# A change to a kernel

A Trainium2 kernel in Tile for eight cores. Each change is traced through the code before it is run; then its result is given, and at the end why.

## The inputs

From the reference program:

~~~python
D_MODEL = 1024
BATCH = 1
SEQ = 512
DEPTH = 1
D_CONV = 1024
CONV_K = 31
D_RNN = 1280
LRU_HEADS = 16
LRU_BLOCK = D_RNN // LRU_HEADS
LRU_CONV_K = 4
LRU_C = 8.0
D_FF = ((int(math.ceil(8 * D_MODEL / 3)) + 255) // 256) * 256
IN_SPLITS = (2 * D_CONV, D_RNN, D_RNN, D_MODEL, D_MODEL)
D_IN = sum(IN_SPLITS)
EPS = 1e-6
kernel_name = "hybrid_conformer_conv_rglru_gated_block"
_drawn_inputs = setup_float32
def setup_float32(seed: int = 0) -> dict:
    key = jax.random.key(0)
    ks = jax.random.split(key, 32)
    f32 = jnp.float32
    L = DEPTH
    def nrm(k, shape, fan_in, scale=1.0):
        return jax.random.normal(k, shape, f32) * (scale * fan_in ** -0.5)
    def small(k, shape, s=0.02):
        return jax.random.normal(k, shape, f32) * s
    x = jax.random.normal(ks[0], (BATCH, SEQ, D_MODEL), f32)
    a0 = jax.random.uniform(ks[16], (L, D_RNN), f32, 0.9, 0.999)
    lru_lambda = jnp.log(a0) - jnp.log1p(-a0)
    return {
        "x": x,
        "norm1_g": 1.0 + small(ks[1], (L, D_MODEL)),
        "w_in": nrm(ks[2], (L, D_MODEL, D_IN), D_MODEL),
        "b_in": small(ks[3], (L, D_IN)),
        "conv_dw_w": nrm(ks[4], (L, CONV_K, D_CONV), CONV_K),
        "conv_dw_b": small(ks[5], (L, D_CONV)),
        "conv_ln_g": 1.0 + small(ks[6], (L, D_CONV)),
        "conv_ln_b": small(ks[7], (L, D_CONV)),
        "conv_w_out": nrm(ks[8], (L, D_CONV, D_MODEL), D_CONV),
        "conv_b_out": small(ks[9], (L, D_MODEL)),
        "lru_conv_w": nrm(ks[10], (L, LRU_CONV_K, D_RNN), LRU_CONV_K),
        "lru_conv_b": small(ks[11], (L, D_RNN)),
        "lru_wa": nrm(ks[12], (L, LRU_HEADS, LRU_BLOCK, LRU_BLOCK), LRU_BLOCK),
        "lru_ba": small(ks[13], (L, D_RNN)),
        "lru_wx": nrm(ks[14], (L, LRU_HEADS, LRU_BLOCK, LRU_BLOCK), LRU_BLOCK),
        "lru_bx": small(ks[15], (L, D_RNN)),
        "lru_lambda": lru_lambda,
        "lru_w_out": nrm(ks[17], (L, D_RNN, D_MODEL), D_RNN),
        "w_mix_out": nrm(ks[18], (L, D_MODEL, D_MODEL), D_MODEL),
        "norm2_g": 1.0 + small(ks[19], (L, D_MODEL)),
        "ffn_w1": nrm(ks[20], (L, D_MODEL, D_FF), D_MODEL),
        "ffn_w3": nrm(ks[21], (L, D_MODEL, D_FF), D_MODEL),
        "ffn_w2": nrm(ks[22], (L, D_FF, D_MODEL), D_FF),
        "norm_f_g": 1.0 + small(ks[23], (D_MODEL,)),
    }
def setup_float32(seed=0):
    import zlib
    import numpy as np
    out = dict(_drawn_inputs(seed))
    spreads = {}
    factors = {'norm1_g': 5.179,
     'b_in': 2.971,
     'conv_dw_b': 16.362,
     'conv_ln_g': 40.078,
     'conv_ln_b': 42.212,
     'conv_b_out': 30.379,
     'lru_conv_b': 11.073,
     'lru_ba': 41.321,
     'lru_bx': 35.742,
     'norm2_g': 16.303,
     'norm_f_g': 24.489}
    for name, (base, spread) in spreads.items():
        noise = np.random.default_rng([zlib.crc32(name.encode()), seed]).standard_normal(out[name].shape)
        drawn = base * np.exp(spread * noise) if base else spread * noise
        out[name] = __import__('jax').numpy.asarray(drawn.astype(out[name].dtype))
    for name, factor in factors.items():
        out[name] = (out[name] * factor).astype(out[name].dtype)
    return out
def setup_inputs():
    return {k: jnp.asarray(v).astype(jnp.bfloat16) for k, v in setup_float32(0).items()}
~~~

## The kernel

This version passes the check below.

~~~python
from concourse import bass, mybir
from concourse.masks import make_identity
AF = mybir.ActivationFunctionType
ALU = mybir.AluOpType
E = mybir.EngineType
BF = mybir.dt.bfloat16
F32 = mybir.dt.float32
EIGHT = ("core_a", "core_b", "hbm")
GROUPS = [list(range(8))]
EPS = 1e-6
def input_shard_spec():
    return {
        "conv_dw_w": (None, None, EIGHT),
        "conv_dw_b": (None, EIGHT),
        "lru_conv_w": (None, None, EIGHT),
        "lru_conv_b": (None, EIGHT),
        "lru_wa": (None, EIGHT, None, None),
        "lru_wx": (None, EIGHT, None, None),
        "lru_ba": (None, EIGHT),
        "lru_bx": (None, EIGHT),
        "lru_lambda": (None, EIGHT),
        "ffn_w1": (None, None, EIGHT),
        "ffn_w3": (None, None, EIGHT),
        "ffn_w2": (None, EIGHT, None),
    }
def bc(ap, dim, n):
    a = ap.unsqueeze(dim)
    shape = list(a.shape)
    shape[dim] = n
    return a.broadcast_to(shape)
def kernel(tc, ins, outs):
    nc = tc.nc
    out = outs[0]
    from contextlib import ExitStack
    with ExitStack() as es:
        es.enter_context(nc.allow_low_precision("bf16 activations"))
        es.enter_context(nc.allow_non_contiguous_dma("weight slices"))
        es.enter_context(tc.manual_schedule(engines={E.PE, E.Activation, E.DVE, E.Pool, E.SP}))
        P = es.enter_context(tc.sbuf_pool(name="sb", bufs=1))
        PS = es.enter_context(tc.psum_pool(name="ps", bufs=8))
        reuse = dict(hs="junk0", gel0="junk1", gel1="thg", snd_h0="s8a", snd_h1="s8b",
                     xc="x0", xg="a_sb", xn="T0", un="T1", ma="hT3", mb="hT4", squ="u2", sqx="hT6",
                     s1_0="x0", s1_1="x1", s1_2="x2", s3_0="hT0", s3_1="hT1", s3_2="hT2", sl_0="hT3", sl_1="hT4",
                     sl_2="s8a", fT0="a_sb", fT1="u2", fT2="s8b", snd_f0="T0", snd_f1="T1", snd_f2="A0", snd_f3="A1",
                     snd_o0="hT5", snd_o1="hT6", snd_o2="hT0", snd_o3="hT1", jo0="A20", jo1="A21", jo2="hT2", jo3="hT3", th00="x0", th01="x1", th10="x2", th11="x3", tha="y0",
                     snd_g="y1", mw0="junk0", IX0="th00", IX1="th10", mult0="y0m", mult1="y1m", w1_0="y0", mw2="w_gab")
        def sb(shape, dt, name):
            return P.tile(shape, dt, name=name, tag=reuse.get(name, name))
        def ps(shape=(128, 512), dt=F32):
            return PS.tile(list(shape), dt, name="ps", tag="ps")
        def mm(o, l, r, start, stop, **kw):
            nc.tensor.matmul(o, lhsT=l, rhs=r, start=start, stop=stop, skip_group_check=True, **kw)
        rcv_g = sb([128, 8, 2, 64], BF, "rcv_g")
        rcv_h = [sb([80, 8, 64], BF, f"rcv_h{h}") for h in range(2)]
        rcv_u = sb([128, 8, 64], BF, "rcv_u")
        rcv_x = [sb([128, 8, 2, 64], BF, f"rcv_x{i}") for i in range(4)]
        rcv_r = sb([128, 8, 64], F32, "rcv_r")
        NJ = 4
        rcv_f = [sb([128, 1024], BF, f"rcv_f{j}") for j in range(NJ)]
        rcv_o = [sb([128, 1024], BF, f"rcv_o{j}") for j in range(NJ)]
        shared = [rcv_g, *rcv_h, rcv_u, *rcv_x, rcv_r, *rcv_f, *rcv_o]
        cc = es.enter_context(
            tc.collective(replica_groups=GROUPS, shared_outs=[t[:] for t in shared], sems=len(shared))
        )
        nsem = [0]
        def a2a(dst, src):
            s = cc.sems[nsem[0]]
            nsem[0] += 1
            inc = cc.remote_dma_broadcast_einops(dst, src, remote_sem=s, rearrange="R p S f -> S p R f")
            cc.wait_inc(s, inc, acquire=[dst])
        def ag(dst, src):
            s = cc.sems[nsem[0]]
            nsem[0] += 1
            inc = cc.remote_dma_broadcast_einops(dst, src, remote_sem=s, repeat="R p f -> S p R f")
            cc.wait_inc(s, inc, acquire=[dst])
        r1 = sb([8, 128], BF, "r1")
        nc.scalar.dma_start(out=r1[:], in_=ins["norm1_g"][0].rearrange("(k p) -> k p", p=128))
        rA = sb([14, 80], BF, "rA")
        rB = sb([6, 80], BF, "rB")
        rC = sb([34, 128], BF, "rC")
        rD = sb([26, 128], BF, "rD")
        x_sb = [sb([128, 1024], BF, f"x{i}") for i in range(4)]
        for i in range(4):
            nc.sync.dma_start(out=x_sb[i][:], in_=ins["x"][0, i * 128:(i + 1) * 128, :])
        nc.sync.dma_start(out=rA[4:12, :], in_=ins["lru_conv_w"][0].rearrange("k (h p) -> (k h) p", p=80))
        nc.sync.dma_start(out=rA[12:14, :], in_=ins["lru_conv_b"][0].rearrange("(h p) -> h p", p=80))
        pid = nc.sync.partition_id()
        b_in = ins["b_in"]
        for j, c in ((0, 2048), (2, 3328)):
            nc.sync.dma_start(out=rA[j:j + 2, :],
                              in_=b_in[0, bass.ds(pid * 160 + c, 160)].rearrange("(h p) -> h p", p=80))
        epst = sb([128, 1], F32, "epst")
        nc.gpsimd.memset(epst[:], EPS)
        ident = sb([128, 128], BF, "ident")
        make_identity(nc, ident[:])
        U = sb([128, 4, 540], BF, "U")
        nc.gpsimd.memset(U[:, :, 0:32], 0.0)
        zp = [sb([80, 515], BF, f"zp{h}") for h in range(2)]
        for h in range(2):
            nc.gpsimd.memset(zp[h][:, 0:3], 0.0)
        W4 = sb([128, 4, 8], F32, "W4")
        nc.gpsimd.memset(W4[:], 0.0)
        for o, n in ((4, "lru_lambda"), (0, "lru_ba"), (2, "lru_bx")):
            nc.gpsimd.dma_start(out=rB[o:o + 2, :], in_=ins[n][0].rearrange("(h p) -> h p", p=80))
        nc.gpsimd.dma_start(out=rC[0:31, :], in_=ins["conv_dw_w"][0])
        nc.gpsimd.dma_start(out=rC[31:32, :], in_=ins["conv_dw_b"][:, :])
        wab = [sb([80, 2, 80], BF, n) for n in ("lwa", "lwx")]
        for t, n in zip(wab, ("lru_wa", "lru_wx")):
            nc.gpsimd.dma_start(out=t[:], in_=ins[n][0].rearrange("h i j -> i h j"))
        w_in = ins["w_in"][0].rearrange("(k p) c -> p k c", p=128)
        def win(off, per, name, pieces):
            t = sb([128, 8, per], BF, name)
            n = 8 // pieces
            for i in range(pieces):
                nc.sync.dma_start(out=t[:, i * n:(i + 1) * n, :],
                                  in_=w_in[:, i * n:(i + 1) * n, bass.ds(pid * per + off, per)])
            return t
        w_rx = win(2048, 160, "w_rx", 2)
        w_a = win(0, 128, "w_a", 2)
        for j, c in ((32, 0), (33, 1024)):
            nc.sync.dma_start(out=rC[j:j + 1, :], in_=b_in[:, bass.ds(pid * 128 + c, 128)])
        w_g = win(1024, 128, "w_g", 2)
        w_rg = win(3328, 160, "w_rg", 2)
        nc.sync.dma_start(out=rD[0:2, :], in_=b_in[0, bass.ds(pid * 256 + 4608, 256)].rearrange("(b p) -> b p", p=128))
        w_gab = win(4608, 256, "w_gab", 2)
        x_own = sb([64, 1024], BF, "x_own")
        nc.sync.dma_start(out=x_own[:], in_=ins["x"][0, bass.ds(pid * 64, 64), :])
        lw = sb([80, 16, 1024], BF, "lw")
        lwv = ins["lru_w_out"][0].rearrange("(r h p) c -> p h r c", p=80, h=2)
        for h in range(2):
            for i in range(2):
                nc.sync.dma_start(out=lw[:, h * 8 + i * 4:h * 8 + i * 4 + 4, :], in_=lwv[:, h, i * 4:(i + 1) * 4, :])
        bout = sb([1, 1024], BF, "bout")
        nc.sync.dma_start(out=bout[:], in_=ins["conv_b_out"][:, :])
        cw = sb([128, 8, 1024], BF, "cw")
        cwv = ins["conv_w_out"][0].rearrange("(k p) c -> p k c", p=128)
        for i in range(4):
            nc.sync.dma_start(out=cw[:, i * 2:(i + 1) * 2, :], in_=cwv[:, i * 2:(i + 1) * 2, :])
        mwv = ins["w_mix_out"][0].rearrange("(k p) c -> p k c", p=128)
        mwk = [None] * 8
        def load_mix(k, n):
            t = sb([128, n, 1024], BF, f"mw{k}")
            nc.sync.dma_start(out=t[:], in_=mwv[:, k:k + n, :])
            for i in range(n):
                mwk[k + i] = t[:, i, :]
        warm = sb([128, 1], F32, "warm")
        nc.scalar.activation(out=warm[:], in_=epst[:], func=AF.Sqrt)
        ones = sb([128, 128], BF, "ones")
        nc.vector.memset(ones[:], 1.0)
        quad = sb([128, 128], F32, "quad")
        sdel = sb([128, 32], BF, "sdel")
        nc.vector.tensor_tensor(out=sdel[:], in0=ident[:, 0:32], in1=ident[:, 32:64], op=ALU.add)
        for j in (2, 3):
            nc.vector.tensor_tensor(out=sdel[:], in0=sdel[:], in1=ident[:, j * 32:(j + 1) * 32], op=ALU.add)
        sel = sb([128, 32], BF, "sel")
        nc.vector.memset(sel[:, 16:32], 0.0)
        nc.vector.tensor_tensor(out=sel[:, 0:16], in0=sdel[:, 0:16], in1=sdel[:, 16:32], op=ALU.add)
        for q in range(4):
            nc.vector.tensor_copy(out=quad[:, q * 32:(q + 1) * 32], in_=sdel[:])
        def turn(rows, n, w, name):
            t = ps((w, n), BF)
            nc.tensor.transpose(t[:], rows[:], ident[:n, :n])
            c = sb([w, n], F32, name)
            nc.vector.tensor_copy(out=c[:], in_=t[:])
            return c
        ss = [sb([128, 1], F32, f"ss{i}") for i in range(4)]
        rs = [sb([128, 1], F32, f"rs{i}") for i in range(4)]
        dg = [sb([128, 128], BF, f"dg{i}") for i in range(4)]
        junk = [sb([128, 1024], BF, f"junk{i}") for i in range(2)]
        def sq_act(i):
            nc.scalar.activation(out=junk[0][:], in_=x_sb[i][:], func=AF.Square, accum_out=ss[i][:])
        def sq_dve(i):
            nc.vector.scalar_tensor_tensor(out=junk[1][:], in0=x_sb[i][:], scalar=1.0, in1=x_sb[i][:],
                                           op0=ALU.mult, op1=ALU.mult, accum_out=ss[i][:])
        def rsq(i):
            nc.scalar.activation(out=ss[i][:], in_=ss[i][:], func=AF.Sqrt, scale=1.0 / 1024, bias=epst[:])
            nc.vector.reciprocal(out=rs[i][:], in_=ss[i][:])
            nc.vector.tensor_scalar(out=dg[i][:], in0=ident[:], scalar1=rs[i][:], scalar2=None, op0=ALU.mult)
        hT = [sb([128, 512], BF, f"hT{k}") for k in range(8)]
        def turn_x(half):
            tk = [ps() for _ in range(4)]
            for i in range(2):
                for k in range(8):
                    c = k % 2 * 256 + i * 128
                    mm(tk[k // 2][:, c:c + 128], x_sb[half * 2 + i][:, k * 128:(k + 1) * 128],
                       dg[half * 2 + i][:], i == 0 and k % 2 == 0, True)
            return [tk[k // 2][:, k % 2 * 256:k % 2 * 256 + 256] for k in range(8)]
        def evac_x(half, tk, ks):
            for k in ks:
                o = hT[k][:, half * 256:half * 256 + 256]
                if k % 2 == 0:
                    nc.scalar.activation(out=o, in_=tk[k], func=AF.Copy, scale=g1[:, k:k + 1])
                else:
                    nc.vector.tensor_scalar(out=o, in0=tk[k], scalar1=g1[:, k:k + 1], scalar2=None,
                                            op0=ALU.mult)
        def proj(w, c0, m, t=None, ks=range(8), ts=slice(0, 512)):
            t = ps() if t is None else t
            for k in ks:
                mm(t[:m, 0:ts.stop - ts.start], w[:, k, c0:c0 + m], hT[k][:, ts], k == 0, k == 7)
            return t
        g1 = turn(r1, 8, 128, "g1")
        sq_act(0)
        sq_dve(1)
        rsq(0)
        rsq(1)
        sq_act(2)
        tkA = turn_x(0)
        sq_dve(3)
        rsq(2)
        evac_x(0, tkA, (0, 1))
        rsq(3)
        evac_x(0, tkA, range(2, 8))
        tkB = turn_x(1)
        evac_x(1, tkB, range(8))
        cA = turn(rA, 14, 80, "cA")
        d4 = sb([80, 8, 80], BF, "d4")
        nc.gpsimd.tensor_tensor(out=d4[:], in0=bc(ident[:80, :80], 1, 8), in1=bc(cA[:, 4:12], 2, 80), op=ALU.mult)
        for o, n in ((2, "conv_ln_g"), (10, "conv_ln_b"), (18, "norm2_g")):
            nc.gpsimd.dma_start(out=rD[o:o + 8, :], in_=ins[n][0].rearrange("(k p) -> k p", p=128))
        half = (slice(0, 256), slice(256, 512))
        trx = [[ps(), ps()], None]
        for k in range(8):
            for h in range(2):
                proj(w_rx, h * 80, 80, trx[0][h], (k,), half[0])
        cB = turn(rB, 6, 80, "cB")
        trx[1] = [ps(), ps()]
        for k in range(8):
            for h in range(2):
                proj(w_rx, h * 80, 80, trx[1][h], (k,), half[1])
        hb = sb([80, 4], F32, "hb")
        nc.vector.tensor_scalar(out=hb[:], in0=cB[:, 0:4], scalar1=0.5, scalar2=None, op0=ALU.mult)
        sp4 = sb([80, 2], F32, "sp4")
        t1 = sb([80, 2], F32, "t1")
        t2 = sb([80, 2], F32, "t2")
        lam = cB[:, 4:6]
        nc.vector.tensor_scalar(out=t1[:], in0=lam, scalar1=-1.0, scalar2=None, op0=ALU.mult)
        nc.vector.tensor_tensor(out=t1[:], in0=t1[:], in1=lam, op=ALU.min)
        nc.vector.tensor_scalar(out=t2[:], in0=lam, scalar1=-1.0, scalar2=0.0, op0=ALU.mult, op1=ALU.max)
        nc.scalar.activation(out=t1[:], in_=t1[:], func=AF.Exp)
        nc.scalar.activation(out=t1[:], in_=t1[:], func=AF.Ln, bias=1.0)
        nc.scalar.activation(out=warm[:], in_=epst[:], func=AF.Tanh)
        xb = [sb([80, 512], BF, f"xb{h}") for h in range(2)]
        for q in range(2):
            for h in range(2):
                nc.vector.tensor_scalar(out=zp[h][:, 3 + q * 256:259 + q * 256], in0=trx[q][h][:80, 0:256],
                                        scalar1=cA[:, h:h + 1], scalar2=None, op0=ALU.add)
        cC = turn(rC, 34, 128, "cC")
        ta = None
        for q in range(2):
            for h in range(2):
                t = ps()
                for k in range(4):
                    mm(t[:80, 0:256], d4[:, 2 * k + h, :], zp[h][:, k + q * 256:k + q * 256 + 256], k == 0, k == 3)
                nc.vector.tensor_scalar(out=xb[h][:, q * 256:q * 256 + 256], in0=t[:80, 0:256],
                                        scalar1=cA[:, 12 + h:13 + h], scalar2=None, op0=ALU.add)
            if q == 0:
                ta = proj(w_a, 0, 128, None, range(0, 2))
        nc.vector.tensor_tensor(out=sp4[:], in0=t1[:], in1=t2[:], op=ALU.add)
        nc.vector.tensor_scalar(out=sp4[:], in0=sp4[:], scalar1=4.0, scalar2=None, op0=ALU.mult)
        for g in range(4):
            for j in range(4):
                n = 8 if j < 3 else 7
                src = cC[32 * g:32 * (g + 1), (2 - j) % 4:31:4]
                nc.gpsimd.tensor_scalar(out=W4[32 * j:32 * (j + 1), g, 8 - n:8], in0=src[:, 0:n],
                                        scalar1=0.5, scalar2=None, op0=ALU.mult)
        cL = sb([128, 4, 8, 32], BF, "cL")
        nc.gpsimd.tensor_tensor(
            out=cL[:].rearrange("p g i c -> p (g i) c"),
            in0=bc(sdel[:], 1, 32),
            in1=bc(W4[:].rearrange("p g i -> p (g i)"), 2, 32),
            op=ALU.mult,
        )
        hbg = sb([128, 1], F32, "hbg")
        nc.vector.tensor_scalar(out=hbg[:], in0=cC[:, 33:34], scalar1=0.5, scalar2=None, op0=ALU.mult)
        th = [[sb([80, 512], F32, f"th{h}{gi}") for gi in range(2)] for h in range(2)]
        y = [sb([80, 512], F32, f"y{h}") for h in range(2)]
        T = [sb([80, 512], F32, f"T{h}") for h in range(2)]
        A = [sb([80, 512], F32, f"A{h}") for h in range(2)]
        A2 = [sb([80, 512], F32, f"A2{h}") for h in range(2)]
        V = T
        IX = [sb([80, 512], BF, f"IX{h}") for h in range(2)]
        def gates(h):
            for gi in range(2):
                t = ps()
                mm(t[:80, :], wab[gi][:, h, :], xb[h][:], True, True)
                nc.scalar.activation(out=th[h][gi][:], in_=t[:80, :], func=AF.Tanh, scale=0.5,
                                     bias=hb[:, 2 * gi + h:2 * gi + h + 1])
        def decay(h):
            nc.scalar.activation(out=T[h][:], in_=y[h][:], func=AF.Tanh)
            nc.scalar.activation(out=A2[h][:], in_=y[h][:], func=AF.Exp, scale=-2.0)
            nc.scalar.activation(out=A[h][:], in_=y[h][:], func=AF.Exp, scale=-1.0)
        def y_of(h):
            nc.vector.tensor_scalar(out=y[h][:], in0=th[h][0][:], scalar1=1.0, scalar2=sp4[:, h:h + 1], op0=ALU.add,
                                    op1=ALU.mult)
        def ix_of(h):
            nc.vector.scalar_tensor_tensor(out=IX[h][:], in0=th[h][1][:], scalar=1.0, in1=xb[h][:], op0=ALU.add,
                                           op1=ALU.mult)
        def v_of(h):
            nc.vector.scalar_tensor_tensor(out=V[h][:], in0=A2[h][:], scalar=1.0, in1=T[h][:], op0=ALU.add,
                                           op1=ALU.mult)
        gates(0)
        y_of(0)
        proj(w_a, 0, 128, ta, range(2, 8))
        decay(0)
        a_sb = sb([128, 512], BF, "a_sb")
        nc.vector.tensor_scalar(out=a_sb[:], in0=ta[:], scalar1=cC[:, 32:33], scalar2=None, op0=ALU.add)
        gates(1)
        ix_of(0)
        y_of(1)
        tg = proj(w_g, 0, 128)
        thg = sb([128, 512], BF, "thg")
        nc.scalar.activation(out=thg[:], in_=tg[:], func=AF.Tanh, scale=0.5, bias=hbg[:])
        decay(1)
        u2 = sb([128, 512], BF, "u2")
        nc.vector.scalar_tensor_tensor(out=u2[:], in0=thg[:], scalar=1.0, in1=a_sb[:], op0=ALU.add, op1=ALU.mult)
        for g in range(4):
            for j in range(4):
                o = U[32 * j:32 * (j + 1), g, 28 + j:540]
                i_ = u2[32 * g:32 * (g + 1), 0:512 - j]
                (nc.gpsimd if j == 3 else nc.vector).tensor_copy(out=o, in_=i_)
        v_of(0)
        v_of(1)
        mu_ = [sb([80, 512], BF, f"mult{h}") for h in range(2)]
        for h in range(2):
            nc.scalar.activation(out=mu_[h][:], in_=V[h][:], func=AF.Sqrt, scale=0.25)
        ix_of(1)
        hs = sb([80, 2, 512], BF, "hs")
        for h in range(2):
            nc.vector.tensor_tensor(out=IX[h][:], in0=IX[h][:], in1=mu_[h][:], op=ALU.mult)
            nc.vector.tensor_tensor_scan(out=hs[:, h, :], data0=A[h][:], data1=IX[h][:], initial=0.0,
                                         op0=ALU.mult, op1=ALU.add)
        trg = [proj(w_rg, 0, 80), proj(w_rg, 80, 80)]
        cD = turn(rD, 26, 128, "cD")
        hbd = sb([128, 2], F32, "hbd")
        nc.vector.tensor_scalar(out=hbd[:], in0=cD[:, 0:2], scalar1=0.5, scalar2=None, op0=ALU.mult)
        tcv = ps()
        for i in range(8):
            for g in range(4):
                mm(tcv[32 * g:32 * (g + 1), :], cL[:, g, i, :], U[:, g, 4 * i:4 * i + 512], i == 0, i == 7,
                   tile_position=(0, 32 * g))
        snd_u = sb([128, 512], BF, "snd_u")
        nc.scalar.activation(out=snd_u[:], in_=tcv[:], func=AF.Identity, bias=cC[:, 31:32])
        a2a(rcv_u[:], snd_u[:].rearrange("p (s t) -> p s t", s=8))
        for h in range(2):
            gel = sb([80, 512], BF, f"gel{h}")
            nc.scalar.activation(out=gel[:], in_=trg[h][:80, :], func=AF.Gelu_apprx_tanh, bias=cA[:, 2 + h:3 + h])
            snd_h = sb([80, 512], BF, f"snd_h{h}")
            nc.vector.tensor_tensor(out=snd_h[:], in0=hs[:, h, :], in1=gel[:], op=ALU.mult)
            a2a(rcv_h[h][:], snd_h[:].rearrange("p (s t) -> p s t", s=8))
        for k in (0, 2, 4, 6):
            load_mix(k, 2)
        snd_g = sb([128, 8, 2, 64], BF, "snd_g")
        tha = sb([128, 2, 512], BF, "tha")
        def gate_out(gi):
            t = proj(w_gab, gi * 128, 128)
            nc.scalar.activation(out=tha[:, gi, :], in_=t[:], func=AF.Tanh, scale=0.5, bias=hbd[:, gi:gi + 1])
            nc.vector.tensor_scalar(out=snd_g[:, :, gi, :], in0=tha[:, gi, :].rearrange("p (s t) -> p s t", s=8),
                                    scalar1=0.5, scalar2=0.5, op0=ALU.mult, op1=ALU.add)
        gate_out(0)
        f2 = lambda t: t[:].rearrange("p s h t -> p s (h t)")
        gate = rcv_g[:].rearrange("p r b t -> p (r b) t")
        squ = sb([128, 8, 64], BF, "squ")
        nc.vector.tensor_tensor(out=squ[:], in0=rcv_u[:], in1=rcv_u[:], op=ALU.mult)
        ps_mu = ps()
        for r in range(8):
            mm(ps_mu[:, 0:64], ones[:], rcv_u[:, r, :], r == 0, r == 7)
        ps_sq = ps()
        for r in range(8):
            mm(ps_sq[:, 0:64], ones[:], squ[:, r, :], r == 0, r == 7)
        ps_b = ps()
        def lru_out(h):
            for r in range(8):
                for c in range(8):
                    mm(ps_b[:, c * 64:(c + 1) * 64], lw[:, h * 8 + r, c * 128:(c + 1) * 128], rcv_h[h][:, r, :],
                       h == 0 and r == 0 and c == 0, h == 1 and r == 7)
        mu = sb([128, 64], F32, "mu")
        nc.vector.tensor_scalar(out=mu[:], in0=ps_mu[:, 0:64], scalar1=1.0 / 1024, scalar2=None, op0=ALU.mult)
        xc = sb([128, 8, 64], BF, "xc")
        nc.vector.tensor_tensor(out=xc[:], in0=rcv_u[:], in1=bc(mu[:], 1, 8), op=ALU.subtract)
        var = sb([128, 64], F32, "var")
        nc.vector.tensor_tensor(out=mu[:], in0=mu[:], in1=mu[:], op=ALU.mult)
        nc.vector.scalar_tensor_tensor(out=var[:], in0=ps_sq[:, 0:64], scalar=1.0 / 1024, in1=mu[:], op0=ALU.mult,
                                       op1=ALU.subtract)
        nc.vector.tensor_scalar(out=var[:], in0=var[:], scalar1=0.0, scalar2=None, op0=ALU.max)
        nc.scalar.activation(out=var[:], in_=var[:], func=AF.Sqrt, bias=epst[:])
        nc.scalar.activation(out=warm[:], in_=epst[:], func=AF.Silu)
        xg = sb([128, 8, 64], BF, "xg")
        nc.vector.tensor_tensor(out=xg[:], in0=xc[:], in1=bc(cD[:, 2:10], 2, 64), op=ALU.mult)
        rv = sb([128, 64], F32, "rv")
        nc.vector.reciprocal(out=rv[:], in_=var[:])
        gate_out(1)
        a2a(f2(rcv_g), f2(snd_g))
        xn = sb([128, 8, 64], BF, "xn")
        un = sb([128, 8, 64], BF, "un")
        for q in range(2):
            k4 = slice(4 * q, 4 * q + 4)
            nc.vector.tensor_tensor(out=xn[:, k4, :], in0=xg[:, k4, :], in1=bc(rv[:], 1, 4), op=ALU.mult)
            nc.vector.tensor_tensor(out=xn[:, k4, :], in0=xn[:, k4, :], in1=bc(cD[:, 10 + 4 * q:14 + 4 * q], 2, 64),
                                    op=ALU.add)
            nc.scalar.activation(out=un[:, k4, :], in_=xn[:, k4, :], func=AF.Silu)
        FT = ((0, 128), (128, 128), (256, 96))
        w1k, w3k = [], []
        for i in range(2):
            for lst, n, nm in ((w1k, "ffn_w1", "w1"), (w3k, "ffn_w3", "w3")):
                v = ins[n][0].rearrange("(k p) c -> p k c", p=128)
                t = sb([128, 4, 352], BF, f"{nm}_{i}")
                nc.sync.dma_start(out=t[:], in_=v[:, i * 4:(i + 1) * 4, :])
                lst += [t[:, k, :] for k in range(4)]
        w2 = [sb([n, 1024], BF, f"w2_{i}") for i, (o, n) in enumerate(FT)]
        for t, (o, n) in zip(w2, FT):
            nc.sync.dma_start(out=t[:], in_=ins["ffn_w2"][0, o:o + n, :])
        gF = sb([128, 256], BF, "gF")
        for q in range(4):
            nc.sync.dma_start(
                out=gF[q * 32:(q + 1) * 32, :],
                in_=bc(ins["norm_f_g"][q * 256:(q + 1) * 256], 0, 32),
            )
        v3 = lambda t: t[:].rearrange("p (c t) -> p c t", c=8)
        lru_out(0)
        lru_out(1)
        mb = sb([128, 8, 64], BF, "mb")
        nc.vector.tensor_tensor(out=mb[:], in0=v3(ps_b), in1=gate[:, 8:16, :], op=ALU.mult)
        ps_a = ps()
        for c in range(8):
            mm(ps_a[:, c * 64:(c + 1) * 64], bout[:, c * 128:(c + 1) * 128], ones[0:1, 0:64], c == 0, False)
        for q in range(2):
            for k in range(4 * q, 4 * q + 4):
                for c in range(8):
                    mm(ps_a[:, c * 64:(c + 1) * 64], cw[:, k, c * 128:(c + 1) * 128], un[:, k, :], False, k == 7)
        ma = sb([128, 8, 64], BF, "ma")
        for q in range(2):
            k4 = slice(4 * q, 4 * q + 4)
            nc.vector.tensor_tensor(out=ma[:, k4, :], in0=v3(ps_a)[:, k4, :], in1=gate[:, k4, :], op=ALU.mult)
            nc.vector.tensor_tensor(out=ma[:, k4, :], in0=ma[:, k4, :], in1=mb[:, k4, :], op=ALU.add)
        ps_x = [ps() for _ in range(4)]
        for c in range(8):
            mm(ps_x[c // 2][:, c % 2 * 64:c % 2 * 64 + 64], x_own[:, c * 128:(c + 1) * 128], ident[:64, :64], c % 2 == 0,
               False)
        snd_x = [sb([128, 2, 64], BF, f"snd_x{i}") for i in range(4)]
        sqx = sb([128, 8, 64], BF, "sqx")
        for i in range(4):
            for c in range(2):
                for k in range(8):
                    mm(ps_x[i][:, c * 64:(c + 1) * 64], mwk[k][:, (2 * i + c) * 128:(2 * i + c + 1) * 128], ma[:, k, :],
                       False, k == 7)
            xq = ps_x[i][:, 0:128].rearrange("p (c t) -> p c t", c=2)
            nc.vector.tensor_tensor(out=snd_x[i][:], in0=xq, in1=bc(cD[:, 18 + 2 * i:20 + 2 * i], 2, 64), op=ALU.mult)
            ag(rcv_x[i][:].rearrange("p r c t -> p r (c t)"), snd_x[i][:].rearrange("p c t -> p (c t)"))
            nc.scalar.activation(out=sqx[:, 2 * i:2 * i + 2, :], in_=xq, func=AF.Square)
        x2r = sb([128, 8, 80], BF, "x2r")
        nc.gpsimd.memset(x2r[:, :, 64:80], 0.0)
        ps_v = ps()
        for r in range(8):
            mm(ps_v[:, 0:64], ones[:], sqx[:, r, :], r == 0, r == 7)
        rstd = sb([128, 64], F32, "rstd")
        nc.scalar.activation(out=rstd[:], in_=ps_v[:, 0:64], func=AF.Sqrt, scale=1.0 / 1024, bias=epst[:])
        nc.vector.reciprocal(out=rstd[:], in_=rstd[:])
        ag(rcv_r[:], rstd[:])
        for i in range(4):
            nc.scalar.copy(out=x2r[:, 2 * i:2 * i + 2, 0:64], in_=ps_x[i][:, 0:128].rearrange("p (c t) -> p c t", c=2))
        nc.scalar.activation(out=warm[:], in_=epst[:], func=AF.Silu)
        rB_ = rcv_r[:].rearrange("p r t -> p (r t)")
        up = [[ps(), ps()] for _ in FT]
        def ffn_up(fi, cs):
            o, n = FT[fi]
            for w, t in zip((w1k, w3k), up[fi]):
                for c in cs:
                    mm(t[:n, :].rearrange("p (r t) -> p r t", r=8), w[c][:, o:o + n], rcv_x[c // 2][:, :, c % 2, :],
                       c == 0, c == 7)
        for fi in range(3):
            ffn_up(fi, (0, 1))
        fT = []
        for fi, (o, n) in enumerate(FT):
            ffn_up(fi, range(2, 8))
            s1 = sb([n, 512], F32, f"s1_{fi}")
            s3 = sb([n, 512], BF, f"s3_{fi}")
            f = sb([n, 512], BF, f"fT{fi}")
            nc.vector.tensor_tensor(out=s1[:], in0=up[fi][0][:n, :], in1=rB_[:n, :], op=ALU.mult)
            sl = sb([n, 512], BF, f"sl_{fi}")
            nc.scalar.activation(out=sl[:], in_=s1[:], func=AF.Silu)
            nc.vector.tensor_tensor(out=s3[:], in0=up[fi][1][:n, :], in1=rB_[:n, :], op=ALU.mult)
            sjt = lambda t: t[:].rearrange("k (s j t) -> k j s t", s=8, j=NJ)
            nc.vector.tensor_tensor(out=f[:].rearrange("k (j s t) -> k j s t", s=8, j=NJ), in0=sjt(sl), in1=sjt(s3),
                                    op=ALU.mult)
            fT.append(f)
        nc.scalar.activation(out=warm[:], in_=epst[:], func=AF.Sqrt)
        down = {}
        def ffn_down(j, fis):
            if j not in down:
                down[j] = [ps(), ps()]
            for fi in fis:
                w = fT[fi][:, j * 128:(j + 1) * 128]
                for h in range(2):
                    mm(down[j][h][:], w, w2[fi][:, h * 512:(h + 1) * 512], fi == 0, fi == 2)
        def scatter(j):
            sf = sb([128, 1024], BF, f"snd_f{j}")
            nc.scalar.copy(out=sf[:, 0:512], in_=down[j][0][:])
            nc.vector.tensor_copy(out=sf[:, 512:1024], in_=down[j][1][:])
            s = cc.sems[nsem[0]]
            nsem[0] += 1
            inc = cc.remote_dma_broadcast_einops(rcv_f[j][:], sf[:], remote_sem=s, rearrange="R (S p) f -> S (R p) f")
            cc.wait_inc(s, inc, acquire=[rcv_f[j][:]])
        ov = out[0].rearrange("(r j t) c -> j r t c", r=8, j=NJ)
        def finish(j):
            po = pso[j]
            for q in range(4):
                mm(po[32 * q:32 * q + 32], sel[:], rcv_f[j][:, q * 256:(q + 1) * 256], False, True,
                   tile_position=(0, 32 * q))
            jo = sb([128, 256], BF, f"jo{j}")
            so = sb([128, 1], F32, f"so{j}")
            nc.scalar.activation(out=jo[:], in_=po, func=AF.Square, accum_out=so[:])
            pp = ps()
            mm(pp[:, 0:1], quad[:], so[:], True, True)
            ro = sb([128, 1], F32, f"ro{j}")
            nc.scalar.activation(out=ro[:], in_=pp[:, 0:1], func=AF.Sqrt, scale=1.0 / 1024, bias=epst[:])
            nc.vector.reciprocal(out=ro[:], in_=ro[:])
            so_ = sb([128, 256], BF, f"snd_o{j}")
            nc.vector.scalar_tensor_tensor(out=so_[:], in0=po, scalar=ro[:], in1=gF[:], op0=ALU.mult, op1=ALU.mult)
            s = cc.sems[nsem[0]]
            nsem[0] += 1
            inc = 0
            for q in range(4):
                inc += cc.remote_dma_broadcast_einops(rcv_o[j][:, q * 256:(q + 1) * 256], so_[32 * q:32 * q + 16, :],
                                                      remote_sem=s, repeat="R t f -> S (R t) f")
            cc.wait_inc(s, inc, acquire=[rcv_o[j][:]])
            nc.sync.dma_start(out=ov[j], in_=rcv_o[j][:])
        pso = {}
        def residual(j):
            pso[j] = ps()[:, 0:256]
            for c in range(2):
                for q in range(4):
                    mm(pso[j][32 * q:32 * q + 32, c * 128:c * 128 + 128], x2r[:, 2 * q + c, j * 16:j * 16 + 32], ident[:],
                       c == 0, False, tile_position=(0, 32 * q))
        ffn_down(0, (0, 1))
        ffn_down(1, (0,))
        ffn_down(0, (2,))
        scatter(0)
        ffn_down(1, (1, 2))
        scatter(1)
        ffn_down(2, (0, 1, 2))
        scatter(2)
        residual(0)
        residual(1)
        finish(0)
        ffn_down(3, (0, 1, 2))
        scatter(3)
        residual(2)
        residual(3)
        for j in range(1, NJ):
            finish(j)
~~~

## The check

Each version is built for the chip and then run in the instruction-level simulator with its race detector on. The run must end, and the outputs must be finite and agree with the reference within bounds. A version can fail by a data race, a semaphore race, a deadlock, NaN or inf, wrong values, a read of memory that it has not written, or a refusal by the build. The simulator fills memory that was never written with NaN and refuses most reads of bytes that still belong to an earlier tile. Tile gives a tile its slot at its first write; tiles of one tag take their slots in the order in which the code first writes them, while other ready work may be reordered; a deadlock over slots is found when the kernel is built.

## Change 1, to the kernel above

~~~diff
--- before.py
+++ after.py
@@ -42,8 +42,8 @@
                      xc="x0", xg="a_sb", xn="T0", un="T1", ma="hT3", mb="hT4", squ="u2", sqx="hT6",
                      s1_0="x0", s1_1="x1", s1_2="x2", s3_0="hT0", s3_1="hT1", s3_2="hT2", sl_0="hT3", sl_1="hT4",
                      sl_2="s8a", fT0="a_sb", fT1="u2", fT2="s8b", snd_f0="T0", snd_f1="T1", snd_f2="A0", snd_f3="A1",
-                     snd_o0="hT5", snd_o1="hT6", snd_o2="hT0", snd_o3="hT1", jo0="A20", jo1="A21", jo2="hT2", jo3="hT3", th00="x0", th01="x1", th10="x2", th11="x3", tha="y0",
-                     snd_g="y1", mw0="junk0", IX0="th00", IX1="th10", mult0="y0m", mult1="y1m", w1_0="y0", mw2="w_gab")
+                     snd_o0="hT5", snd_o1="hT6", snd_o2="hT0", snd_o3="hT1", jo0="A20", jo1="A21", jo2="hT2", jo3="hT7", th00="x0", th01="x1", th10="x2", th11="x3", tha="y0",
+                     snd_g="y1", mw2="junk0", w2_0="hT3", IX0="th00", IX1="th10", mult0="y0m", mult1="y1m", w1_0="y0")
         def sb(shape, dt, name):
             return P.tile(shape, dt, name=name, tag=reuse.get(name, name))
         def ps(shape=(128, 512), dt=F32):
@@ -143,6 +143,7 @@
             nc.sync.dma_start(out=t[:], in_=mwv[:, k:k + n, :])
             for i in range(n):
                 mwk[k + i] = t[:, i, :]
+        load_mix(0, 2)
         warm = sb([128, 1], F32, "warm")
         nc.scalar.activation(out=warm[:], in_=epst[:], func=AF.Sqrt)
         ones = sb([128, 128], BF, "ones")
@@ -157,6 +158,8 @@
         nc.vector.tensor_tensor(out=sel[:, 0:16], in0=sdel[:, 0:16], in1=sdel[:, 16:32], op=ALU.add)
         for q in range(4):
             nc.vector.tensor_copy(out=quad[:, q * 32:(q + 1) * 32], in_=sdel[:])
+        wz = sb([128, 512], BF, "wz")
+        nc.vector.memset(wz[:], 0.0)
         def turn(rows, n, w, name):
             t = ps((w, n), BF)
             nc.tensor.transpose(t[:], rows[:], ident[:n, :n])
@@ -199,6 +202,9 @@
                 mm(t[:m, 0:ts.stop - ts.start], w[:, k, c0:c0 + m], hT[k][:, ts], k == 0, k == 7)
             return t
         g1 = turn(r1, 8, 128, "g1")
+        pw = ps()
+        for i in range(6):
+            mm(pw[:], ident[:], wz[:], True, True)
         sq_act(0)
         sq_dve(1)
         rsq(0)
@@ -347,8 +353,9 @@
             snd_h = sb([80, 512], BF, f"snd_h{h}")
             nc.vector.tensor_tensor(out=snd_h[:], in0=hs[:, h, :], in1=gel[:], op=ALU.mult)
             a2a(rcv_h[h][:], snd_h[:].rearrange("p (s t) -> p s t", s=8))
-        for k in (0, 2, 4, 6):
+        for k in (2, 4, 6):
             load_mix(k, 2)
+        f2 = lambda t: t[:].rearrange("p s h t -> p s (h t)")
         snd_g = sb([128, 8, 2, 64], BF, "snd_g")
         tha = sb([128, 2, 512], BF, "tha")
         def gate_out(gi):
@@ -357,7 +364,8 @@
             nc.vector.tensor_scalar(out=snd_g[:, :, gi, :], in0=tha[:, gi, :].rearrange("p (s t) -> p s t", s=8),
                                     scalar1=0.5, scalar2=0.5, op0=ALU.mult, op1=ALU.add)
         gate_out(0)
-        f2 = lambda t: t[:].rearrange("p s h t -> p s (h t)")
+        gate_out(1)
+        a2a(f2(rcv_g), f2(snd_g))
         gate = rcv_g[:].rearrange("p r b t -> p (r b) t")
         squ = sb([128, 8, 64], BF, "squ")
         nc.vector.tensor_tensor(out=squ[:], in0=rcv_u[:], in1=rcv_u[:], op=ALU.mult)
@@ -388,8 +396,6 @@
         nc.vector.tensor_tensor(out=xg[:], in0=xc[:], in1=bc(cD[:, 2:10], 2, 64), op=ALU.mult)
         rv = sb([128, 64], F32, "rv")
         nc.vector.reciprocal(out=rv[:], in_=var[:])
-        gate_out(1)
-        a2a(f2(rcv_g), f2(snd_g))
         xn = sb([128, 8, 64], BF, "xn")
         un = sb([128, 8, 64], BF, "un")
         for q in range(2):
@@ -406,15 +412,6 @@
                 t = sb([128, 4, 352], BF, f"{nm}_{i}")
                 nc.sync.dma_start(out=t[:], in_=v[:, i * 4:(i + 1) * 4, :])
                 lst += [t[:, k, :] for k in range(4)]
-        w2 = [sb([n, 1024], BF, f"w2_{i}") for i, (o, n) in enumerate(FT)]
-        for t, (o, n) in zip(w2, FT):
-            nc.sync.dma_start(out=t[:], in_=ins["ffn_w2"][0, o:o + n, :])
-        gF = sb([128, 256], BF, "gF")
-        for q in range(4):
-            nc.sync.dma_start(
-                out=gF[q * 32:(q + 1) * 32, :],
-                in_=bc(ins["norm_f_g"][q * 256:(q + 1) * 256], 0, 32),
-            )
         v3 = lambda t: t[:].rearrange("p (c t) -> p c t", c=8)
         lru_out(0)
         lru_out(1)
@@ -447,6 +444,15 @@
             nc.vector.tensor_tensor(out=snd_x[i][:], in0=xq, in1=bc(cD[:, 18 + 2 * i:20 + 2 * i], 2, 64), op=ALU.mult)
             ag(rcv_x[i][:].rearrange("p r c t -> p r (c t)"), snd_x[i][:].rearrange("p c t -> p (c t)"))
             nc.scalar.activation(out=sqx[:, 2 * i:2 * i + 2, :], in_=xq, func=AF.Square)
+        w2 = [sb([n, 1024], BF, f"w2_{i}") for i, (o, n) in enumerate(FT)]
+        for t, (o, n) in zip(w2, FT):
+            nc.sync.dma_start(out=t[:], in_=ins["ffn_w2"][0, o:o + n, :])
+        gF = sb([128, 256], BF, "gF")
+        for q in range(4):
+            nc.sync.dma_start(
+                out=gF[q * 32:(q + 1) * 32, :],
+                in_=bc(ins["norm_f_g"][q * 256:(q + 1) * 256], 0, 32),
+            )
         x2r = sb([128, 8, 80], BF, "x2r")
         nc.gpsimd.memset(x2r[:, :, 64:80], 0.0)
         ps_v = ps()
~~~

### Trace

1. The diff in order.
   - `reuse`: `jo3` goes from `hT3` to `hT7`. `mw2` goes from `w_gab` to `junk0`. `mw0` loses its alias. `w2_0` gains `hT3`.
   - `load_mix(0, 2)` moves up behind the `cw` loads.
   - New tile `wz` [128,512] BF, memset on the Vector engine.
   - New PSUM tile `pw`, with six matmuls of `ident` and `wz`.
   - The later mix loop starts at 2.
   - `f2` moves up, and `gate_out(1)` and the `rcv_g` exchange move ahead of `squ`.
   - The loads of `w2` and `gF` move from before `lru_out` to after the mix loop.

2. Space. Per partition `mw0` adds 4096 bytes, `wz` adds 1024, and `hT3` grows from 1024 to 2048. The own slot of `w2_0` (2048) goes away, so the net is +4096. The large items are: receives 31744, `lw` 32768, `cw` 16384, x 8192, in-projection weights 13312, hT tags 9216, T/A/A2 12288, the mix tags beyond `junk0` 12288, and w1/w3/w2 about 15.4 KB. With the rest the total is near 195000 bytes, about 191 KiB. The Trainium skill's SBUF page gives about 208 KiB usable, so there is room.

3. Warm-up matmuls. Does `pw` read or write anything unready? `wz` is fully written by `nc.vector.memset(wz[:], 0.0)`, and `ident` by `make_identity`. The output is [128,512] F32, 2048 bytes, exactly one bank, and each matmul has start and stop True. Both operands are BF in SBUF. `pw` has no reader, so its slot frees after the sixth matmul. The ring has eight slots: `g1`'s turn takes one, `pw` one, and `turn_x(0)` four. Tile orders the reuse, so nothing holds the ring.

4. Tag `junk0`: first writes in code order are `junk0` (`sq_act`), `hs` (the scan), then `mw2`. The last reader of `hs` is the `snd_h` multiply for h=1, which comes before the mix loop. `mw2` is [128,2,1024], 4096 bytes, the size the tag already had for the old `mw0`. `w_gab` is now alone in its tag, so both `gate_out` calls read intact weights.

5. Moved exchange. Semaphores follow `nsem`: `rcv_u` 0, `rcv_h` 1 and 2, `rcv_g` 3, in the same call sequence as before. All cores run the same code. `gate_out(1)` needs `hT0..7`, `w_gab`, `hbd` and `tha`, all made earlier. `snd_g` is fully written for gi=0 and gi=1 before the send. `tha` sits in `y0` after `y[0]`, and `w1_0` takes that tag afterwards, still in code order. This move closes.

6. Tag `hT7`: `hT7` is last read by `gate_out(1)`, and `jo3` is written in `finish(3)`. Only those two use the tag, and `jo3` needs 512 bytes. It closes.

7. Tag `hT3`. Its users by name are now `hT3`, `ma="hT3"`, `w2_0="hT3"` and `sl_0="hT3"`, with `bufs=1`. First writes in code order:
   - `hT3`, in `evac_x`;
   - `ma`, in the gated mix, after `hT3`'s last reader `gate_out(1)`;
   - `w2_0`, by `nc.sync.dma_start(out=t[:], in_=ins["ffn_w2"][0, o:o + n, :])`, which now stands after the `ps_x` loop that holds the last read of `ma`;
   - `sl_0`, by `nc.scalar.activation(out=sl[:], in_=s1[:], func=AF.Silu)` at fi=0.

   The step from `ma` to `w2_0` is sound: the mix matmuls at i=3 release `ma`.

8. When is `w2_0` released, for `sl_0` to take the slot? Its readers are `mm(down[j][h][:], w, w2[fi][:, h * 512:(h + 1) * 512], fi == 0, fi == 2)` with fi=0. The first is `ffn_down(0, (0, 1))`, a middle one `ffn_down(2, ...)`, the last `ffn_down(3, (0, 1, 2))`. Every one has `w = fT[0][:, j*128...]` as stationary operand.

9. Who writes `fT[0]`? The multiply with `in0=sjt(sl), in1=sjt(s3)` at fi=0, and `sl` there is `sl_0`. So `sl_0` waits for the slot of `w2_0`, that slot waits for `ffn_down(3)`, and that waits for `fT0`, which waits for `sl_0`. Could reordering put `sl_0` first? Tiles of a tag are first written in code order, and the `w2` list stands above `ffn_up`. Could `sl_0` have another slot? `sb` passes `tag=reuse.get(name, name)`, which gives `hT3`, a pool with one buffer. The cycle stands.

10. The other moved tiles, `w2_1`, `w2_2` and `gF`, have own tags and are loaded before `ffn_down` and `finish` read them.

11. Weighing: steps 2 to 6 and 10 leave nothing. Step 9 is a slot cycle fixed by code order, met on every schedule and due to be found at build time. The forecast is a deadlock over the slot of `hT3`, between `w2_0` and `sl_0`.

Verdict before the run: it deadlocks (chance of passing: 2 in 100).

### Result

The version deadlocked.

~~~text
concourse.bass_interp.DeadlockException: Deadlock detected!
Tile sl_0_1053 (needed by I-1054, InstActivation from kernel.py::486) is waiting for a slot of tag 'hT3' of pool 'sb' (bufs=1); all of that tag's slots are held by w2_0_987.
If the tiles on a line above must be live at the same time, raise bufs= for their tag or give some of them another tag.
Core 0, ins I-1056, InstTensorTensor from kernel.py::489 deadlocked waiting for instruction I-1054, InstActivation from kernel.py::486 to complete in instruction I-1056
Core 0, ins I-1072, InstTensorTensor from kernel.py::484 deadlocked waiting for instruction I-1056, InstTensorTensor from kernel.py::489 to start in instruction I-1072
Core 0, ins I-1074, InstActivation from kernel.py::486 deadlocked waiting for instruction I-1072, InstTensorTensor from kernel.py::484 to complete in instruction I-1074
Core 0, ins I-1074, InstActivation from kernel.py::486 deadlocked waiting for instruction I-1054, InstActivation from kernel.py::486 to start in instruction I-1074
Core 0, ins I-1075, InstTensorTensor from kernel.py::487 deadlocked waiting for instruction I-1072, InstTensorTensor from kernel.py::484 to start in instruction I-1075
Core 0, ins I-1076, InstTensorTensor from kernel.py::489 deadlocked waiting for instruction I-1074, InstActivation from kernel.py::486 to complete in instruction I-1076
Core 0, ins I-1076, InstTensorTensor from kernel.py::489 deadlocked waiting for instruction I-1075, InstTensorTensor from kernel.py::487 to complete in instruction I-1076
Core 0, ins I-1092, InstTensorTensor from kernel.py::484 deadlocked waiting for instruction I-1076, InstTensorTensor from kernel.py::489 to start in instruction I-1092
Core 0, ins I-1094, InstActivation from kernel.py::486 deadlocked waiting for instruction I-1092, InstTensorTensor from kernel.py::484 to complete in instruction I-1094
Core 0, ins I-1094, InstActivation from kernels/tile_own_f
~~~

## Trying a fix

Step 9 found it: `sl_0_1053`, first written by I-1054 at line 486, waits for the one slot of `hT3`, held by `w2_0_987`. I-1056 at line 489 waits in turn for I-1054. The change's `w2_0="hT3"` set it off; `sl_0` needs a tag released before `ffn_up` ends, and `hT5` is one.

~~~diff
--- before.py
+++ after.py
@@ -41,5 +41,5 @@
         reuse = dict(hs="junk0", gel0="junk1", gel1="thg", snd_h0="s8a", snd_h1="s8b",
                      xc="x0", xg="a_sb", xn="T0", un="T1", ma="hT3", mb="hT4", squ="u2", sqx="hT6",
-                     s1_0="x0", s1_1="x1", s1_2="x2", s3_0="hT0", s3_1="hT1", s3_2="hT2", sl_0="hT3", sl_1="hT4",
+                     s1_0="x0", s1_1="x1", s1_2="x2", s3_0="hT0", s3_1="hT1", s3_2="hT2", sl_0="hT5", sl_1="hT4",
                      sl_2="s8a", fT0="a_sb", fT1="u2", fT2="s8b", snd_f0="T0", snd_f1="T1", snd_f2="A0", snd_f3="A1",
                      snd_o0="hT5", snd_o1="hT6", snd_o2="hT0", snd_o3="hT1", jo0="A20", jo1="A21", jo2="hT2", jo3="hT7", th00="x0", th01="x1", th10="x2", th11="x3", tha="y0",
~~~

`hT5` then serves `hT5`, `sl_0` and `snd_o0` in that order: `gate_out(1)` reads the first last, and the multiply into `fT0` frees the second before `finish(0)`. `hT3` keeps `hT3`, `ma` and `w2_0`, with no later claimant. `sl_0` takes 1024 bytes, the size of the tag already, so the total stays. The remaining risk is a second fault hidden by the build stop, in the moved exchange or loads; the trace found none. Chance of passing: 92 in 100.

The patched version passed the check.

The run confirms that moving `sl_0` to `hT5` cures the deadlock and that the outputs agree in the simulator; the patched version was not run on a chip. The patch keeps the whole change, `w2_0` in `hT3` included. `snd_o0` now follows `sl_0` in its tag, and its scaling step already needs data derived from `sl_0`, so no overlap is given up. The run tested the moves only together, so none is proven alone.

## Why change 1 failed

The rule that decides the case is the one for slots: a tile keeps its slot until its last use is done, so in a one-slot tag no use of a tile may depend on a tile that is written later in that tag. It follows from `bufs=1`, the shared tag in `reuse` and the order of first writes.

Before the change `w2_0` had a tag of its own, and `sl_0` followed `ma`, whose readers need nothing from `sl_0`. The build stops while the instructions are being ordered, so no program exists and nothing reaches a chip.

The trace in hindsight. Steps 8 and 9 decided it: they followed `w2_0` to its last reader and back through `fT[0]` to `sl_0`. The order of first writes in step 7 (`hT3`, `ma`, `w2_0`, `sl_0`) holds for the failing version.

In step 5 the count "`rcv_g` 3, in the same call sequence as before" holds, since `rcv_u` takes 0 and `rcv_h` 1 and 2.

The patched version keeps the moved exchange, the warm-up matmuls, `mw2` in `junk0` and `jo3` in `hT7`, which bears out steps 3 to 6 in the simulator. Step 2's total of about 191 KiB was an estimate; the patched version leaves it unchanged and fits.

To carry over. When a change gives a tile the tag of another in a one-slot pool, list all users of that tag in write order and check that no use of a tile depends on a later tile of the same tag.
